# A change to a kernel

A Trainium2 kernel in raw Bass. Each change is traced through the code before it is run; then its result is given, and at the end why.

## The inputs

From the reference program:

~~~python
D_MODEL = 1024
BATCH = 1
SEQ = 256
DEPTH = 2
GRID_W = 64
CTX_LEN = 256
N_MOD = 9
RMS_EPS = 1e-6
GN_EPS = 1e-6
D_FF = 2816
NA_HEADS = 8
NA_HEAD_DIM = 64
NA_WIDTH = NA_HEADS * NA_HEAD_DIM
WIN_R = 8
WIN_C = 16
HY_WIDTH = D_MODEL - NA_WIDTH
HY_BANDS = 8
HY_EMB = 1 + 2 * HY_BANDS
HY_ORDER = 64
HY_TARGET = 1e-2
HY_FAST_PCT = 0.3
HY_SLOW_PCT = 1.5
EVEN_IN = 3 * NA_WIDTH + 3 * HY_WIDTH
EVEN_CAT = NA_WIDTH + HY_WIDTH
RET_HEADS = 4
RET_KEY_DIM = D_MODEL // RET_HEADS
RET_VAL_DIM = 2 * RET_KEY_DIM
RET_QK = RET_HEADS * RET_KEY_DIM
RET_V = RET_HEADS * RET_VAL_DIM
RET_IN = 2 * RET_QK + 2 * RET_V
RET_CHUNK = 128
ROPE_BASE = 10000.0
DEPTH_2 = 1
HEAD_DIM = 64
MIX_WIDTH = D_MODEL
N_HEADS = MIX_WIDTH // HEAD_DIM
N_HEADS_B = N_HEADS // 4
N_HEADS_A = N_HEADS - N_HEADS_B
WIDTH_A = N_HEADS_A * HEAD_DIM
WIDTH_B = N_HEADS_B * HEAD_DIM
DILATED_PATTERNS = ((128, 1), (512, 4), (2048, 16))
DIL_BLOCK = 128
MOBA_BLOCK = 256
MOBA_TOPK = 3
MOBA_QCHUNK = 64
def setup_inputs(seed=0):
    out = dict(first_inputs(seed))
    for name, value in second_inputs(seed + 1).items():
        if name != "x":
            out[name + "_2"] = value
    return out
def setup_inputs(seed=0):
    import zlib
    import numpy as np
    out = dict(_drawn_inputs(seed))
    spreads = {}
    factors = {'na_q_gain': 8.0,
     'na_k_gain': 8.0,
     'na_rpb': 8.0,
     'hy_conv_b': 8.0,
     'hy_fb1': 6.974,
     'hy_fb2': 6.078,
     'hy_fb3': 5.008,
     'hy_freq': 8.0,
     'g_out_b_2': 3.424,
     'g_cross_2': 8.0,
     'g_mem_2': 8.0,
     'g_ffn2_2': 3.884}
    for name, (base, spread) in spreads.items():
        noise = np.random.default_rng([zlib.crc32(name.encode()), seed]).standard_normal(out[name].shape)
        drawn = base * np.exp(spread * noise) if base else spread * noise
        out[name] = jnp.asarray(drawn.astype(out[name].dtype))
    for name, factor in factors.items():
        out[name] = (out[name] * factor).astype(out[name].dtype)
    return out
~~~

## The kernel

This version passes the check below. Parts that the changes do not touch are left out, as marked.

~~~python
import math
from contextlib import ExitStack
import numpy as np
import concourse.bass as bass
from concourse import mybir
ACT = mybir.ActivationFunctionType
ALU = mybir.AluOpType
AXX = mybir.AxisListType.X
F32 = mybir.dt.float32
F16 = mybir.dt.float16
P = 128
D = 1024
DC = D // P
SEQ = 256
# ... lines 15 to 27 left out
RET_HEADS = 4
KC_MAX = FC // 2
W_SCALE = 64.0
def shape_constants():
# ... lines 32 to 62 left out
    inv = np.stack([icos, isin], 0).reshape(2, 2, P, SEQ).transpose(2, 0, 1, 3)
# ... lines 64 to 91 left out
    return {n: np.ascontiguousarray(a, dtype=f) for n, a in dict(
        k_mats=mats, k_head_spread=head_spread, k_fwd=fwd, k_inv=inv, k_emb=emb.T, k_window=window, k_na_mask=na_mask,
        k_onehot=onehot, k_rel_mask=rel_mask, k_rope=rope, k_ret=ret).items()}
def program(nc, io, out):
    ctx = ExitStack()
    with ctx:
# ... lines 98 to 114 left out
        lg = sb("lg", [P, 2 * RET_HEADS])
        lgt = sb("lgt", [P, 8, 2 * RET_HEADS])
        inv = sb("inv", [P, SEQ])
# ... lines 118 to 126 left out
        PS = ctx.enter_context(nc.psum_tensor("PS", [P, 8, 512], F32))
# ... lines 128 to 192 left out
        lo_ready = sem("lo_ready")
        block_used = sem("block_used")
        units_drained = sem("units_drained")
# ... lines 196 to 226 left out
        rm_ready, rc_ready, rq_ready, rv_ready, ri_ready, rr_ready, rn_ready = (
            sem(n) for n in ("rm_ready", "rc_ready", "rq_ready", "rv_ready", "ri_ready", "rr_ready", "rn_ready"))
# ... lines 229 to 257 left out
        GEMMS = []
        def gemm(name, kind, w, kc, blocks, T, cols, rhs, parts=1, tok=False, dest=None, scale=1.0, gate=None, ffn=None, need=(), need_2=None, norm=None):
            g = dict(name=name, kind=kind, w=w, kc=kc, blocks=blocks, T=T, cols=cols, rhs=rhs, parts=parts, tok=tok,
                     dest=dest, scale=scale, gate=gate, ffn=ffn, units=blocks // parts, need=list(need), need_2=need_2, norm=norm, mods=0, m0=0, packed=name == "ret_g", late=None, N=T)
# ... lines 262 to 303 left out
        G["gr"] = gemm("ret_g", "store", w["ret_in"][0][:, 4096:], DC, 8, SEQ, 256, x_rhs, dest=gr)
# ... lines 305 to 336 left out
        def drained(g):
            return g["u0"] + g["units"]
# ... lines 339 to 375 left out
        def drained_chunk(g):
            return lambda c: (early_added, g["r"] + 1) if c == DC - 2 else (units_drained, g["u0"] + c // 2 + 1)
# ... lines 378 to 381 left out
        def gain_norm(name, wait, src=X, h=XH, l=XL, sq=SQ):
# ... lines 383 to 390 left out
        SUM_BANKS = [(2, 3)] * (RET_HEADS - 1) + [(5, 4)]
# ... lines 392 to 404 left out
        def _(sp):
# ... lines 406 to 425 left out
            for g in GEMMS:
                wv = g["w"].rearrange("(c p) n -> p c n", p=P)
                def pair(i, slot_free, g=g, wv=wv):
                    for k in range(2):
                        for t in range(2):
# ... lines 431 to 433 left out
                            elif g["cols"] == 256:
# ... lines 435 to 478 left out
                elif isinstance(g["cols"], list):
                    for i in range(n):
                        pair(i, split_before(i))
                elif begin < n:
# ... lines 483 to 486 left out
        def _(pe):
# ... lines 488 to 523 left out
            def pe_gemm(g, between={}):
# ... lines 525 to 531 left out
                def one(k, kp, pair, w, u, first=False, early=False):
                    if kp == 0 and not (isinstance(u, int) and u < 2):
                        pe.wait_ge(units_drained, u - 1)
# ... lines 535 to 547 left out
                    elif first and g["name"] == "mix_out":
# ... lines 549 to 553 left out
                    elif first and g["name"] == "even_out":
# ... lines 555 to 561 left out
                    elif first and g["norm"] is not None:
# ... lines 563 to 580 left out
                def turn_of(i, mods, first=False):
                    for b in range(2 * g["parts"]):
# ... lines 583 to 587 left out
                        elif mods:
# ... lines 589 to 617 left out
            def pe_kv(n):
# ... lines 619 to 621 left out
                if q == 0:
                    pe.wait_ge(units_drained, G["kc"]["u0"] + max(j - 1, 0))
# ... lines 624 to 643 left out
            def pe_attend(span, values_stored, fill=None):
                lo, hi = span
                for u in range(lo, hi + 3):
# ... lines 647 to 661 left out
                    if lo <= v < hi:
                        pe.wait_ge(probs_ready, v + 1)
                        if v == lo:
                            pe.wait_ge(units_drained, values_stored)
# ... lines 666 to 715 left out
            def filter_step(n):
# ... lines 717 to 725 left out
                elif n == 3:
# ... lines 727 to 739 left out
            gi = {g["name"]: g for g in GEMMS}
            pe_gemm(gi["ffn_0a_in"])
            pe_gemm(gi["ffn_0a_out"], {b: lambda b=b: filter_step(b) for b in range(5)} | {7: lambda: pe.wait_ge(filt_ready, 5)})
            pe_gemm(gi["even_u"])
            pe_gemm(gi["even_qk"])
# ... lines 745 to 758 left out
            pe_gemm(gi["even_v"], {0: turn_z})
# ... lines 760 to 762 left out
                ins = mm(PS[32 * (t % 4):32 * (t % 4) + 32, 4, :], head_sum[t], qk_square[:, t, :], start=(t < 4), stop=(t >= 4),
                         skip_group_check=True)
            ins.then_inc(qk_ms, 1)
            pe.wait_ge(dft_back, 32)
            pe.wait_ge(units_drained, drained(gi["even_v"]))
            spectrum(0)
            pe.wait_ge(qk_root, 1)
            pe.wait_ge(heads_back, 16)
            for half in range(2):
                for t in range(4 * half, 4 * half + 4):
                    if t >= 4:
                        pe.wait_ge(qk_ready, t - 3)
                    mm(PS[:, 1 + t % 4, :], head_spread[:, t, :], head_root[:, :], start=True, stop=True).then_inc(qk_rstd, 1)
                spectrum(1, range(2 * half, 2 * half + 2))
            pe.wait_ge(qk_ready, 8)
            pe.wait_ge(spec_copied, 8)
            def na_score(u):
                part, hp, tiles = NA_UNITS[u]
                if u >= 2:
                    pe.wait_ge(na_probs, NA_EXPS[u - 1])
                for qt in tiles:
                    for h in range(2):
                        rows, k0, q0 = slice(64 * h, 64 * h + 64), SEQ * part, SEQ * part + P * qt
                        ins = mm(PS[:, 4 + 2 * (u % 2) + h, k0 * qt:k0 * qt + BOTH - k0], na_q[rows, hp, q0:q0 + P], qk1[rows, 4 + hp, k0:BOTH],
                                 start=True, stop=True, skip_group_check=True)
                ins.then_inc(na_scores, 1)
            def na_turn(u):
                part, hp, tiles = NA_UNITS[u]
                for h in range(2):
                    pe.wait_ge(na_normed, 2 * u + h + 1)
                    if u >= 1:
                        pe.wait_ge(na_copied, 2 * (u - 1) + h + 1)
                    for i in range(4):
                        at = i if part == 0 else 2 * (i % 2) + i // 2
                        ins = turn(PS[:, 2 + h, P * at:P * at + P], na_p[:, 2 * (u % 2) + h, P * i:P * i + P], eye)
                    ins.then_inc(na_turned, 1)
            def na_values(u):
                part, hp, tiles = NA_UNITS[u]
                e, n = hp + 4 * part, P * len(tiles)
                pe.wait_ge(na_copied, 2 * u + 2)
                if e >= 2:
                    if e < 6:
                        pe.wait_ge(na_low, e - 1)
                    else:
                        pe.wait_ge(ot_lo, e - 5)
                for i in range(BOTH // n):
                    for h in range(2):
                        at = 64 * (2 * hp + h)
                        ins = mm(PS[64 * h:64 * h + 64, e % 2, P * tiles[0]:P * tiles[0] + n], V1[:, 2 * part + i, at:at + 64],
                                 probsT[:, h, n * i:n * i + n], start=(i == 0), stop=(i == BOTH // n - 1), skip_group_check=True)
                ins.then_inc(ot_turned if part else na_out, 1)
            pe.wait_ge(units_drained, drained(gi["even_v"]))
            for u in range(len(NA_UNITS) + 3):
                if u < len(NA_UNITS):
                    na_score(u)
                if u >= 3:
                    na_values(u - 3)
                if 2 <= u < len(NA_UNITS) + 2:
                    na_turn(u - 2)
            pe.wait_ge(y_ready, 4)
            pe.wait_ge(ot_lo, 4)
            for c in range(4):
                if c >= 2:
                    pe.wait_ge(hy_out, c - 1)
                for s in range(2):
                    for n in range(4):
                        ins = mm(PS[:, 2 + c % 2, SEQ * s:SEQ * s + SEQ], hy_spec[s][n][:, P * c:P * c + P], idft[:, n, :],
                                 start=(n == 0), stop=(n == 3), skip_group_check=True)
                ins.then_inc(inv_mm, 1)
            pe_gemm(gi["even_out"])
            pe_gemm(gi["ffn_0b_in"])
            pe_gemm(gi["ffn_0b_out"])
            pe_gemm(gi["ffn_1a_in"])
            pe_gemm(gi["ffn_1a_out"])
            pe_gemm(gi["ret_q"])
            pe_gemm(gi["ret_k"])
            def rotary(t):
                if t in (0, 8):
                    pe.wait_ge(units_drained, drained(gi["ret_q"] if t < 8 else gi["ret_k"]))
                if t >= 2:
# ... lines 843 to 849 stand in the diff
                        pe.wait_ge(rp_ready, n - 1)
                    for c in range(2):
# ... lines 852 to 857 stand in the diff
                for e in range(4):
                    for t in range(4):
                        ins = mm(PS[:, 6 + e // 2, SEQ * (e % 2):SEQ * (e % 2) + SEQ], Vr[:, t, 512 * h + P * e:512 * h + P * e + P],
                                 ret_p[:, 4 * (h % 2) + t, :], start=(t == 0), stop=(t == 3), skip_group_check=True)
                    ins.then_inc(ry_ready, 1)
            def ret_sum(h):
                for e in range(4):
                    pe.wait_ge(ryc_ready, 4 * h + e + 1)
                    ins = mm(PS[:, SUM_BANKS[h][0], 0:SEQ], ones, ret_y[:, 4 * (h % 2) + e, :], start=(e == 0), stop=(e == 3))
                ins.then_inc(rm_ready, 1)
            def ret_squares(h):
                for e in range(4):
# ... lines 870 to 882 stand in the diff
            rotary_pair(0)
# ... lines 884 to 891 stand in the diff
            pe_gemm(gi["ffn_2a_in"])
            pe_gemm(gi["ffn_2a_out"])
            pe_gemm(gi["mix_q"])
            pe.wait_ge(mem_loaded, 16 * 4)
            for c in range(DC):
                if c >= 2:
                    pe.wait_ge(mem_ready, c - 1)
                for t in range(2):
                    ins = turn(PS[:, 6 + c % 2, P * t:P * t + P], mem_tok[:, t, P * c:P * c + P], eye)
                ins.then_inc(mem_turned, 1)
            pe.wait_ge(rstd_held, LATE_AT[7] + 1)
            for t in range(2):
                ins = turn(PS[:, BANK_N + 1, P * t:P * t + P], RR[:, P * t:P * t + P], eye)
            ins.then_inc(rstd_turned, 1)
            pe_gemm(gi["mix_k"])
            pe_sums(MEM_NORM, range(DC))
            pe_gemm(gi["mix_v"], {0: lambda: pe_spread(MEM_NORM)})
            pe.wait_ge(units_drained, drained(gi["mix_k"]))
            pe.wait_ge(h_ready, HH0[MEM_NORM + 1])
            pe.wait_ge(xl_ready, H0[MEM_NORM + 1])
            def rel_sum(p):
                group = p // PAIRS_A
                pe.wait_ge(rel_held, p + 1)
                if p == PAIRS_A:
                    pe.wait_ge(rel_probs, 4 * PAIRS)
                ins = mm(PS[:, SUMS[group], 0:SEQ], ones, rel_sq[:, p % 2, :], start=(p in (0, PAIRS_A)),
                         stop=(p in (PAIRS_A - 1, PAIRS - 1)), skip_group_check=True)
                ins.then_inc(rel_summed, 1)
            done = 0
            for p in range(PAIRS + 1):
                if p < PAIRS:
                    if p:
                        pe.wait_ge(rel_probs, 4 * p)
                    for qt in range(2):
                        nk = P * (qt + 1)
                        for h in range(2):
                            rows = slice(64 * h, 64 * h + 64)
                            ins = mm(PS[:, 4 + h, P * qt:P * qt + nk], qk2[rows, p, P * qt:P * qt + P], qk2[rows, 8 + p, 0:nk],
                                     start=True, stop=True, skip_group_check=True)
                    ins.then_inc(rel_scores, 1)
                if p >= 2:
                    rel_sum(p - 2)
                for _ in range(2 if p < PAIRS else 0):
                    pe_kv(done)
                    done += 1
                if p >= 1:
                    if p == 1:
                        pe.wait_ge(units_drained, drained(gi["mix_v"]))
                    for h in range(2):
                        pe.wait_ge(rel_normed, 2 * (p - 1) + h + 1)
                        if p >= 2:
                            pe.wait_ge(rel_copied, 2 * (p - 2) + h + 1)
                        for i in range(3):
                            ins = turn(PS[:, 2 + h, P * i:P * i + P], rel_p[:, 2 * ((p - 1) % 2) + h, P * i:P * i + P], eye)
                        ins.then_inc(rel_turned, 1)
                for _ in range(2 if p < PAIRS - 1 else 1):
                    pe_kv(done)
                    done += 1
                if p >= 1:
                    pe.wait_ge(rel_copied, 2 * (p - 1) + 2)
                    if p >= 2:
                        pe.wait_ge(rel_held, p - 1)
                    for i in range(2):
                        for h in range(2):
                            at = 64 * (2 * (p - 1) + h)
                            ins = mm(PS[64 * h:64 * h + 64, 0, P * i:SEQ], V2[:, i, at:at + 64], rel_pT[:, h, SEQ * i:SEQ * i + SEQ - P * i],
                                     start=(i == 0), stop=(i == 1), skip_group_check=True)
                    ins.then_inc(rel_out, 1)
            rel_sum(PAIRS - 1)
            pe_gemm(gi["mix_out"])
            pe_gemm(gi["cross_q"])
            pe.wait_ge(units_drained, drained(gi["cross_q"]))
            pe_attend(CROSS, drained(gi["cross_q"]))
            pe.wait_ge(out_done, CROSS[1])
            pe_turn_out(O2, 2, range(8), 12)
            pe_gemm(gi["cross_out"])
            pe_gemm(gi["ffn_2b_in"])
            pe_gemm(gi["ffn_2b_out"])
            for c in range(DC):
                pe.wait_ge(h_ready, HH0[11] + c + 1)
# ... lines 972 to 976 left out
        def _(act):
# ... lines 978 to 1012 left out
            def act_gemm(g, after, between={}):
                n, T, u0 = g["blocks"] // 2, g["T"], g["u0"]
                def silu(i, k):
                    if g["late"] is not None:
                        bias = shift_out[:, k, 0:1] if g["N"] > T else 0.0
                        act.wait_ge(units_drained, u0 + k + 1 + 2 * i)
# ... lines 1019 to 1022 left out
                def hidden(i, k):
                    if g["late"] is not None:
                        act.wait_ge(hidden_ready, FC * LATE_FFNS.index(g["name"]) + k + 1 + 2 * i)
                    else:
                        act.wait_ge(units_drained, u0 + k + 1 + 2 * i)
# ... lines 1028 to 1104 left out
            def act_root(n):
                T = NORMS[n]["T"]
                act.wait_ge(inv_ready, n + 1)
                act.activation(root[:, 0:T // 4], inv[:, 0:T // 4], ACT.Sqrt, scale=float(D)).then_inc(root_ready, 1)
# ... lines 1109 to 1168 left out
            def filter_step(n):
# ... lines 1170 to 1172 left out
                elif n == 4:
# ... lines 1174 to 1184 left out
            def convolve(n):
                tile, dst = conv_tile(n)
                if n == 0:
                    act.wait_ge(units_drained, drained(G["u1"]))
# ... lines 1189 to 1201 left out
            def qk_squares():
                act.wait_ge(units_drained, drained(G["qk1"]))
# ... lines 1204 to 1209 left out
                    act.wait_ge(spec_mm, 4 * s + n + 1)
                    copy(hy_spec[s][n], PS[:, (5, 6, 7, 0)[n], :]).then_inc(spec_copied, 1)
                    if s == 0 and n == 1:
                        act.wait_ge(qk_inv, 1)
                        act.activation(head_root[:, :], head_inv[:, :], ACT.Sqrt).then_inc(qk_root, 1)
                        act.activation(warm[:, 0:1], mats[:, 1, 0:1], ACT.Exp)
            def na_exps(u):
                part, hp, tiles = NA_UNITS[u]
                act.wait_ge(na_max, u + 1)
                n = BOTH // len(tiles)
                for h in range(2):
                    for j in range(len(tiles)):
                        at = na_at + NA_EXPS[u] + h * len(tiles) + j
                        act.activation(na_p[:, 2 * (u % 2) + h, n * j:n * j + n], PS[:, 4 + 2 * (u % 2) + h, n * j:n * j + n], ACT.Exp,
                                       bias=stats[:, 0, at:at + 1], accum_out=stats[:, 1, at:at + 1]).then_inc(na_probs, 1)
            def na_copies(u):
                for h in range(2):
                    act.wait_ge(na_turned, 2 * u + h + 1)
                    if u >= 1:
                        act.wait_ge(*((na_out, u) if u <= NA_LAT else (ot_turned, u - NA_LAT)))
                    copy(probsT[:, h, :], PS[:, 2 + h, :]).then_inc(na_copied, 1)
            def na_hold(u):
                part, hp, tiles = NA_UNITS[u]
                if tiles[-1] == 1:
                    act.wait_ge(*((ot_turned, u - NA_LAT + 1) if part else (na_out, u + 1)))
                    back = PS[:, (hp + 4 * part) % 2, 0:SEQ].rearrange("p (q n) -> p q n", q=2)[:, :, ::-1]
                    copy(XH[:, hp, SEQ * part:SEQ * part + SEQ].rearrange("p (q n) -> p q n", q=2), back).then_inc(ot_hi if part else na_held, 1)
            for u in range(len(NA_UNITS) + 3):
                if u >= 3:
                    na_hold(u - 3)
                if 2 <= u < len(NA_UNITS) + 2:
                    na_copies(u - 2)
                if u < len(NA_UNITS):
                    na_exps(u)
            for c in range(4):
                act.wait_ge(hy_out, c + 1)
                copy(XH[:, 4 + c, :], hy_z[:, c, :]).then_inc(hy_hi, 1)
            run("even_out")
            run("ffn_0b_in")
            act.wait_ge(rel_vec, 1)
            act.dma_start(rel_dram, relvec[:, :]).then_inc(rel_stored, 16)
            run("ffn_0b_out", between={3: lg_step})
            run("ffn_1a_in")
            def decays(h):
                if h == 0:
                    act.wait_ge(ret_loaded, 32)
                    act.wait_ge(lg_ready, 1)
                else:
                    act.wait_ge(dec_ready, h)
                for n, (d, m) in enumerate(((h, 0), (RET_HEADS + h, 0), (h, 3), (RET_HEADS + h, 4))):
                    act.activation(ret_e[:, n, :], ret_k[:, m, :], ACT.Exp, scale=lg[:, d:d + 1]).then_inc(dec_exp, 1)
            run("ffn_1a_out", between={b: lambda h=b - 2: decays(h) for b in range(2, 2 + RET_HEADS)})
            run("ret_q")
            run("ret_k")
            run("ret_v")
            def gate(b):
                act.wait_ge(block_used, G["gr"]["w0"] + b + 1)
                act.activation(gr[:, 2 * b:2 * b + 2, :], PS[:, b % 2, :].rearrange("p (t n) -> p t n", t=2), ACT.Silu,
                               scale=1.0 / W_SCALE).then_inc(units_drained, 1)
            def outputs(h):
                if h == 0:
                    act.wait_ge(dec_ready, RET_HEADS)
                if h >= 2:
                    act.wait_ge(zl_ready, 4 * (h - 1))
                for e in range(4):
                    act.wait_ge(ry_ready, 4 * h + 2 * (e // 2) + 2)
                    copy(ret_y[:, 4 * (h % 2) + e, :], PS[:, 6 + e // 2, SEQ * (e % 2):SEQ * (e % 2) + SEQ]).then_inc(ryc_ready, 1)
            def ret_square(h):
                if h == 0:
                    act.wait_ge(rope_ready, 16)
                else:
                    act.wait_ge(rv_ready, h)
                for e in range(4):
                    act.wait_ge(rc_ready, 4 * h + e + 1)
                    act.activation(ret_sq[:, e, :], ret_y[:, 4 * (h % 2) + e, :], ACT.Square).then_inc(rq_ready, 1)
            def ret_root(h):
                act.wait_ge(ri_ready, h + 1)
                act.activation(root[:, :], inv[:, :], ACT.Sqrt).then_inc(rr_ready, 1)
            def gated(h):
                for e in range(4):
# ... lines 1290 to 1304 stand in the diff
            run("ret_out")
            run("ffn_1b_in")
            run("ffn_1b_out")
            run("ffn_2a_in")
            run("ffn_2a_out")
            run("mix_q")
            act.activation(warm[:, 1:2], mats[:, 1, 0:1], ACT.Sqrt)
            for c in range(DC):
                act.wait_ge(mem_turned, c + 1)
                copy(memX[:, c, :], PS[:, 6 + c % 2, 0:SEQ]).then_inc(mem_ready, 1)
            squares(MEM_NORM, range(DC))
            run("mix_k")
            act_root(MEM_NORM)
            run("mix_v", between={1: lambda: act_apply(MEM_NORM)})
            def kv_split(j):
                g, b = kv_next(j)
                split(g, b // 2, b % 2)
            def hold(p):
                act.wait_ge(rel_out, p + 1)
                if p >= 2:
                    act.wait_ge(rel_summed, p - 1)
                back = PS[:, 0, 0:SEQ].rearrange("p (q n) -> p q n", q=2)[:, :, ::-1]
                copy(rel_o[:, p, :].rearrange("p (q n) -> p q n", q=2), back)
                act.activation(rel_sq[:, p % 2, :].rearrange("p (q n) -> p q n", q=2), back, ACT.Square).then_inc(rel_held, 1)
            def copies(p):
                for h in range(2):
                    act.wait_ge(rel_turned, 2 * p + h + 1)
                    if p >= 1:
                        act.wait_ge(rel_out, p)
                    copy(rel_pT[:, h, :], PS[:, 2 + h, 0:3 * P]).then_inc(rel_copied, 1)
            def root_of(group):
                act.wait_ge(rel_inverse, group + 1)
                act.activation(rel_root[:, group, :], rel_inv[:, group, :], ACT.Sqrt).then_inc(rel_rooted, 1)
            for p in range(PAIRS):
                if p >= 2:
                    hold(p - 2)
                if p >= 1:
                    kv_split(p + 1)
                for h in range(2):
                    for qt in range(2):
                        act.wait_ge(rel_max, 2 * p + 2)
                        keys, n = slice(P * qt, P * qt + P * (qt + 1)), rel_at + 4 * p + 2 * h + qt
                        act.activation(rel_p[:, 2 * (p % 2) + h, keys], PS[:, 4 + h, keys], ACT.Exp, bias=stats[:, 0, n:n + 1],
                                       accum_out=stats[:, 1, n:n + 1]).then_inc(rel_probs, 1)
                if p >= 1:
                    copies(p - 1)
            hold(PAIRS - 2)
            act.activation(warm[:, 1:2], mats[:, 1, 0:1], ACT.Sqrt)
            root_of(0)
            copies(PAIRS - 1)
            for c in range(3):
                act.wait_ge(rel_scaled, c + 1)
                copy(XH[:, c, 0:SEQ], rel_o[:, c, :]).then_inc(ot_hi, 1)
                if c == 0:
                    hold(PAIRS - 1)
            for c in range(3, PAIRS_A):
                act.wait_ge(rel_pooled, c - 2)
                copy(XH[:, c, 0:SEQ], rel_o[:, c, :], col("g_out_a_2", c)).then_inc(ot_hi, 1)
            kv_split(PAIRS + 1)
            root_of(1)
            for c in range(PAIRS_A, PAIRS):
                act.wait_ge(rel_scaled, c - 2)
                copy(XH[:, c, 0:SEQ], rel_o[:, c, :]).then_inc(ot_hi, 1)
            run("mix_out")
            run("cross_q")
            act_attend(CROSS)
            act_turn_out(range(8), SEQ, 4)
            run("cross_out")
            run("ffn_2b_in")
            run("ffn_2b_out")
            for n in range(4):
                act.wait_ge(fin_turned, n + 1)
                copy(out_tok[:, n % 2, 512 * (n // 2):512 * (n // 2) + 512], PS[:, n, :]).then_inc(fin_copied, 1)
                if n >= 2:
                    act.wait_ge(fin_copied, n + 1)
                    act.dma_start(out[0, P * (n - 2):P * (n - 2) + P, :], out_tok[:, n - 2, :]).then_inc(stored, 16)
        @block.vector
        def _(dve):
            links = [0]
            def link(ins):
# ... lines 1385 to 1388 left out
            def inverse(dst, sums, n, done):
                link(ts(dst, sums, 1.0 / n, EPS, ALU.mult, ALU.add))
                dve.reciprocal(dst, dst).then_inc(done, 1)
# ... lines 1392 to 1433 left out
            def begin_mods(g):
# ... lines 1435 to 1440 left out
                elif g["mods"]:
                    for k in range(2):
                        mod_split(g["m0"], 0, k)
            def dve_gemm(g, after, between={}):
                n, T, u0, w0 = g["blocks"] // 2, g["T"], g["u0"], g["w0"]
                def product(i, k):
                    dve.wait_ge(silu_done, FC * g["ffn"] + k + 1 + 2 * i)
                    stt(ffn_g[:, k, 0:T], PS[:, 2 * k + 1, 0:T], 1.0 / W_SCALE, ffn_s[:, k, 0:T], ALU.mult, ALU.mult)\
                        .then_inc(units_drained, 1)
                def late_drain(i, k):
# ... lines 1451 to 1454 left out
                    stt(ffn_s[:, k, T:2 * T], PS[:, 2 * k, 0:T], 1.0 / W_SCALE, RR[:, :], ALU.mult, ALU.mult).then_inc(units_drained, 1)
# ... lines 1456 to 1463 left out
                def store(i, k):
                    dve.wait_ge(block_used, w0 + k + 1 + 2 * i)
                    if g["late"] is not None:
# ... lines 1467 to 1477 left out
                        ins.then_inc(units_drained, 1)
# ... lines 1479 to 1484 left out
                    ts(dst, src, g["scale"] / W_SCALE, None, ALU.mult).then_inc(units_drained, 1)
# ... lines 1486 to 1515 left out
                elif g["kind"] == "ffn":
# ... lines 1517 to 1548 left out
            def dve_resid(g, after, between={}):
# ... lines 1550 to 1558 left out
                for b in range(2, nb + 1):
                    while u < 3 and g["done"][u] <= b - 2:
                        dve.wait_ge(block_used, g["w0"] + g["done"][u] + 1)
                        add(u).then_inc(units_drained, 1)
# ... lines 1563 to 1581 left out
                add(3, (1,)).then_inc(units_drained, 1)
# ... lines 1583 to 1588 left out
            def dve_inverse(n):
                q = NORMS[n]["T"] // 4
                dve.wait_ge(ms_ready, n + 1)
                dve.reciprocal(inv[:, 0:q], PS[:, BANK_N, 0:q]).then_inc(inv_ready, 1)
# ... lines 1593 to 1660 left out
            def filter_step(n):
# ... lines 1662 to 1674 left out
                elif n == 3:
# ... lines 1676 to 1726 left out
            inverse(head_inv[:, :], PS[:, 4, :], 64, qk_inv)
# ... lines 1728 to 1732 left out
                    to, qk, root_t = (a.rearrange("p (q n) -> p q n", q=4) for a in (to, qk, root_t))
                    to = to[:, :, ::-1]
                stt(to, qk, gain, root_t, ALU.mult, ALU.mult).then_inc(qk_ready, 1)
            def na_weigh(u):
                part, hp, tiles = NA_UNITS[u]
                n, w = BOTH // len(tiles), len(tiles)
                for h in range(2):
                    at = na_at + NA_EXPS[u] + h * w
                    dve.wait_ge(na_probs, NA_EXPS[u] + (h + 1) * w)
                    link(dve.reciprocal(stats[:, 2, at:at + w], stats[:, 1, at:at + w]))
                    for j in range(w):
                        part_p = na_p[:, 2 * (u % 2) + h, n * j:n * j + n]
                        ins = ts(part_p, part_p, stats[:, 2, at + j:at + j + 1], None, ALU.mult)
                    ins.then_inc(na_normed, 1)
            def na_rest(u):
                part, hp, tiles = NA_UNITS[u]
                if tiles[-1] == 1:
                    dve.wait_ge(*((ot_hi, hp + 1) if part else (na_held, hp + 1)))
                    xl, xh = (a[:, hp, SEQ * part:SEQ * part + SEQ].rearrange("p (q n) -> p q n", q=2) for a in (XL, XH))
                    back = PS[:, (hp + 4 * part) % 2, 0:SEQ].rearrange("p (q n) -> p q n", q=2)[:, :, ::-1]
                    tt(xl, back, xh, ALU.subtract).then_inc(ot_lo if part else na_low, 1)
            dve.wait_ge(nab_ready, 16)
            for u in range(len(NA_UNITS) + 3):
                if u < len(NA_UNITS):
                    part, hp, tiles = NA_UNITS[u]
                    dve.wait_ge(na_scores, u + 1)
                    banks = slice(4 + 2 * (u % 2), 6 + 2 * (u % 2))
                    if part == 0:
                        first = 4 * hp + tiles[0]
                        link(tt(PS[:, banks, 0:SEQ], PS[:, banks, 0:SEQ], na_bias[:, first:first + 3:2, :], ALU.add))
                    at = na_at + NA_EXPS[u]
                    scores = PS[:, banks, :].rearrange("p h (j n) -> p h j n", j=len(tiles))
                    dve.tensor_reduce(stats[:, 0, at:at + 2 * len(tiles)].rearrange("p (h j) -> p h j", h=2), scores, AXX, ALU.max,
                                      negate=True).then_inc(na_max, 1)
                if 1 <= u < len(NA_UNITS) + 1:
                    na_weigh(u - 1)
                if u >= 3:
                    na_rest(u - 3)
            for c in range(5):
                if c < 4:
                    dve.wait_ge(inv_mm, c + 1)
                    link(stt(hy_tmp[:, c % 2, :], hy_z[:, c, :], col("hy_bias", c), PS[:, 2 + c % 2, :], ALU.mult, ALU.add))
                    tt(hy_z[:, c, :], hy_tmp[:, c % 2, :], hy_x0[:, c, :], ALU.mult).then_inc(hy_out, 1)
                if c >= 1:
                    dve.wait_ge(hy_hi, c)
                    tt(XL[:, 3 + c, :], hy_z[:, c - 1, :], XH[:, 3 + c, :], ALU.subtract).then_inc(hy_lo, 1)
            run("even_out")
            run("ffn_0b_in")
            mod_finish(32, 54, [(1, 0)], [(0, 8), (1, 2)], [])
            run("ffn_0b_out", between={3: lg_step})
            run("ffn_1a_in")
            mod_finish(54, MOD_BLOCKS, [(1, 1), (1, 2)], [(1, 8)], [(1, 5)])
            run("ffn_1a_out")
            run("ret_q")
            run("ret_k")
            def rotary(t):
                x = qr[:, t, :] if t < 8 else kr[:, t - 8, 0:SEQ]
                dve.wait_ge(rope_mm, t + 1)
                link(tt(rope_t[:, 2 + t % 2, :], PS[:, 4 + t % 2, 0:SEQ], rope[:, 2 * (t % 2) + 1, :], ALU.mult))
                dve.wait_ge(rope_cos, t + 1)
                tt(x, rope_t[:, t % 2, :], rope_t[:, 2 + t % 2, :], ALU.add).then_inc(rope_ready, 1)
            def decayed(h):
                for t in range(4):
                    dve.wait_ge(rs_ready, 4 * h + t + 1)
                    stt(ret_p[:, 4 * (h % 2) + t, :], PS[:, 4 + t % 2, 0:SEQ], 0.0625, decay[:, 4 * h + t, :], ALU.mult, ALU.mult)\
                        .then_inc(rp_ready, 1)
            def centre(h):
                dve.wait_ge(rm_ready, h + 1)
                for e in range(4):
                    y = ret_y[:, 4 * (h % 2) + e, :]
                    stt(y, PS[:, SUM_BANKS[h][0], 0:SEQ], -1.0 / 512, y, ALU.mult, ALU.add).then_inc(rc_ready, 1)
            def gated(h):
                dve.wait_ge(units_drained, G["gr"]["u0"] + 2 * h + 2)
                for e in range(5):
                    if e < 4:
                        y = ret_y[:, 4 * (h % 2) + e, :]
                        dve.wait_ge(rn_ready, 4 * h + e + 1)
                        tt(y, y, gr[:, 4 * h + e, :], ALU.mult).then_inc(rz_ready, 1)
                    if e >= 1:
                        n = 4 * h + e - 1
# ... lines 1813 to 1827 stand in the diff
            rotary_pair(0)
            run("ret_v", between={b: lambda b=b: rotary_pair(b + 1) for b in range(7)})
            dve.wait_ge(dec_ready, RET_HEADS)
            decayed(0)
            run("ret_g", between={b: lambda b=b: head_step(b) for b in range(8)})
            gated(RET_HEADS - 1)
            at = (N_MOD + 6) * DC
            shift, shift_hi, shift_lo = modT[:, at:at + DC, 0:1], XH[:, :, SEQ:SEQ + 1], XL[:, :, SEQ:SEQ + 1]
            link(dve.tensor_copy(shift_hi, shift))
            tt(shift_lo, shift, shift_hi, ALU.subtract)
            run("ret_out")
            run("ffn_1b_in")
            run("ffn_1b_out")
            run("ffn_2a_in")
            run("ffn_2a_out")
            run("mix_q")
            run("mix_k")
            dve.wait_ge(rstd_turned, 1)
            link(dve.tensor_copy(rstd_col[:, :], PS[:, BANK_N + 1, 0:SEQ].rearrange("p (t n) -> p t n", t=2)[:, :, 0]))
            dve_inverse(MEM_NORM)
            run("mix_v", between={1: lambda: dve_apply(MEM_NORM)})
            def kv_store(j):
                g, b = KV[j]
                src, dst = kv_stored(j)
                dve.wait_ge(block_used, g["w0"] + b + 1)
                ts(dst, src, 1.0 / W_SCALE, None, ALU.mult).then_inc(units_drained, 1)
            def kv_split(j):
                g, b = kv_next(j)
                split(g, b // 2, b % 2)
            def group_inverse(group):
                dve.wait_ge(rel_summed, (PAIRS_A, PAIRS)[group])
                inverse(rel_inv[:, group, :], PS[:, SUMS[group], 0:SEQ], (768, 256)[group], rel_inverse)
            def scaled(c):
                group = c // PAIRS_A
                dve.wait_ge(rel_rooted, group + 1)
                stt(rel_o[:, c, :], rel_o[:, c, :], col("g_out_a_2", c), rel_root[:, group, :], ALU.mult, ALU.mult).then_inc(rel_scaled, 1)
            def low(c):
                dve.wait_ge(ot_hi, 4 + c + 1)
                if 3 <= c < PAIRS_A:
                    ins = stt(XL[:, c, 0:SEQ], rel_o[:, c, :], col("g_out_a_2", c), XH[:, c, 0:SEQ], ALU.mult, ALU.subtract)
                else:
                    ins = tt(XL[:, c, 0:SEQ], rel_o[:, c, :], XH[:, c, 0:SEQ], ALU.subtract)
                ins.then_inc(ot_lo, 1)
            dve.wait_ge(rel_back, 16 * 16)
            for p in range(PAIRS):
                dve.wait_ge(rel_scores, p + 1)
                link(tt(PS[:, 4:6, 0:3 * P], PS[:, 4:6, 0:3 * P], rel_bias[:, 2 * p:2 * p + 2, :], ALU.add))
                for qt in range(2):
                    n = rel_at + 4 * p + qt
                    dve.tensor_reduce(stats[:, 0, n:n + 3:2], PS[:, 4:6, P * qt:P * qt + P * (qt + 1)], AXX, ALU.max,
                                      negate=True).then_inc(rel_max, 1)
                if p >= 1:
                    kv_store(p - 1)
                    kv_split(p + 1)
                for h in range(2):
                    n = rel_at + 4 * p + 2 * h
                    dve.wait_ge(rel_probs, 4 * p + 2 * h + 2)
                    link(dve.reciprocal(stats[:, 2, n:n + 2], stats[:, 1, n:n + 2]))
                    for qt in range(2):
                        part = rel_p[:, 2 * (p % 2) + h, P * qt:P * qt + P * (qt + 1)]
                        ins = ts(part, part, stats[:, 2, n + qt:n + qt + 1], None, ALU.mult)
                    ins.then_inc(rel_normed, 1)
            group_inverse(0)
            scaled(0)
            scaled(1)
            low(0)
            scaled(2)
            for c in range(1, 4):
                low(c)
            group_inverse(1)
            low(4)
            low(5)
            kv_store(PAIRS - 1)
            scaled(6)
            scaled(7)
            low(6)
            low(7)
            kv_split(PAIRS + 1)
            run("mix_out")
            run("cross_q")
# ... lines 1908 to 1913 left out
        def _(pool):
# ... lines 1915 to 1926 left out
            for n, name in enumerate(("ret_logit_f", "ret_logit_b")):
                src = bass.AP(tensor=io[name].tensor, offset=0, ap=[[0, P], [1, RET_HEADS]])
                pool.dma_start(lg[:, RET_HEADS * n:RET_HEADS * n + RET_HEADS], src).then_inc(lg_loaded, 16)
# ... lines 1930 to 1987 left out
            for h in range(RET_HEADS):
# ... lines 1989 to 1996 left out
            for t in range(16):
                x = qr[:, t, :] if t < 8 else kr[:, t - 8, 0:SEQ]
                pool.wait_ge(units_drained, drained(G["qr"] if t < 8 else G["kr"]))
# ... lines 2000 to 2002 left out
            for h in range(RET_HEADS):
# ... lines 2004 to 2039 left out
~~~

## The check

Each version is built for the chip and then run in the instruction-level simulator with its race detector on. The run must end, and the outputs must be finite and agree with the reference within bounds. A version can fail by a data race, a semaphore race, a deadlock, NaN or inf, wrong values, a read of memory that it has not written, or a refusal by the build. The simulator fills memory that was never written with NaN and refuses most reads of bytes that still belong to an earlier tile. The race detector takes semaphore waits and drains, with what follows from them, as order. Queue order serves between TensorE's matmuls and transposes, except in the row-tile case below; on another engine it does not order a compute instruction's write after an earlier compute instruction's read, whatever the distance. It also counts as data races, when nothing orders them, two engines on one PSUM bank and 32-partition quadrant, reads included; two matmuls from different row tiles of one tiling mode into one bank and quadrant; and two Pool instructions in which different Q7 cores both read or both write the same 16 partitions, the cores being counted from each operand's start partition. A wait on an engine's compute instruction covers its earlier compute instructions. Most reads of SBUF or PSUM bytes last written under another tensor's name are refused, padding included.

## Change 1, to the kernel above

~~~diff
--- before.py
+++ after.py
@@ -843,7 +843,7 @@
                     pe.wait_ge(rope_ready, t - 1)
                 src = qr[:, t, :] if t < 8 else kr[:, t - 8, 0:SEQ]
                 mm(PS[:, 4 + t % 2, 0:SEQ], rot, src, start=True, stop=True).then_inc(rope_mm, 1)
-            def retain(h):
+            def ret_scores(h):
                 for t in range(4):
                     n = 4 * h + t
                     if n >= 2:
@@ -852,6 +852,7 @@
                         ins = mm(PS[:, 4 + t % 2, 0:SEQ], kr[:, 2 * h + c, P * t:P * t + P], qr[:, 2 * h + c, :],
                                  start=(c == 0), stop=(c == 1))
                     ins.then_inc(rs_ready, 1)
+            def ret_values(h):
                 pe.wait_ge(rp_ready, 4 * h + 4)
                 if h:
                     pe.wait_ge(ryc_ready, 4 * h)
@@ -870,13 +871,17 @@
                     pe.wait_ge(rq_ready, 4 * h + e + 1)
                     ins = mm(PS[:, SUM_BANKS[h][1], 0:SEQ], ones, ret_sq[:, e, :], start=(e == 0), stop=(e == 3))
                 ins.then_inc(rv_ready, 1)
-            def head_step(h):
-                if h:
-                    ret_sum(h - 1)
-                if h < RET_HEADS:
-                    retain(h)
-                if h:
-                    ret_squares(h - 1)
+            def head_step(b):
+                h = b // 2
+                if b % 2 == 0 and h + 1 < RET_HEADS:
+                    ret_scores(h + 1)
+                    ret_sum(h)
+                    ret_values(h + 1)
+                    ret_squares(h)
+                if b == 2 * RET_HEADS - 3:
+                    ret_sum(RET_HEADS - 1)
+                if b == 2 * RET_HEADS - 2:
+                    ret_squares(RET_HEADS - 1)
             def rotary_pair(b):
                 rotary(2 * b)
                 rotary(2 * b + 1)
@@ -884,8 +889,10 @@
             pe_gemm(gi["ret_v"], {b: lambda b=b: rotary_pair(b + 1) for b in range(7)})
             pe.wait_ge(rope_ready, 16)
             pe.wait_ge(units_drained, drained(gi["ret_v"]))
-            head_step(0)
-            pe_gemm(gi["ret_g"], {2 * h + 1: lambda h=h: head_step(h + 1) for h in range(RET_HEADS)})
+            ret_scores(0)
+            ret_values(0)
+            pe_gemm(gi["ret_g"], {b: lambda b=b: head_step(b) for b in range(7)})
+            pe.wait_ge(units_drained, drained(gi["ret_g"]))
             pe_gemm(gi["ret_out"])
             pe_gemm(gi["ffn_1b_in"])
             pe_gemm(gi["ffn_1b_out"])
@@ -1290,15 +1297,18 @@
                     act.wait_ge(rz_ready, 4 * h + e + 1)
                     copy(ZH[4 * h + e], ret_y[:, 4 * (h % 2) + e, :]).then_inc(zh_ready, 1)
             def head_step(b):
+                h = b // 2
                 gate(b)
-                if b % 2:
-                    h = b // 2 + 1
-                    ret_square(h - 1)
-                    if h < RET_HEADS:
-                        outputs(h)
-                    ret_root(h - 1)
-                elif b:
-                    gated(b // 2 - 1)
+                if b % 2 == 0 and h + 1 < RET_HEADS:
+                    ret_square(h)
+                    outputs(h + 1)
+                    ret_root(h)
+                elif b % 2 and h + 1 < RET_HEADS:
+                    gated(h)
+                if b == 2 * RET_HEADS - 3:
+                    ret_square(RET_HEADS - 1)
+                if b == 2 * RET_HEADS - 2:
+                    ret_root(RET_HEADS - 1)
             outputs(0)
             run("ret_g", between={b: lambda b=b: head_step(b) for b in range(8)})
             gated(RET_HEADS - 1)
@@ -1813,15 +1823,17 @@
                         dve.wait_ge(zh_ready, n + 1)
                         tt(ZL[n], ret_y[:, 4 * (h % 2) + e - 1, :], ZH[n], ALU.subtract).then_inc(zl_ready, 1)
             def head_step(b):
-                if b % 2:
-                    h = b // 2 + 1
-                    centre(h - 1)
-                    if h < RET_HEADS:
-                        decayed(h)
-                    dve.wait_ge(rv_ready, h)
-                    inverse(inv[:, :], PS[:, SUM_BANKS[h - 1][1], 0:SEQ], 512, ri_ready)
-                elif b:
-                    gated(b // 2 - 1)
+                h = b // 2
+                if b % 2 == 0:
+                    if h + 1 < RET_HEADS:
+                        decayed(h + 1)
+                        centre(h)
+                    dve.wait_ge(rv_ready, h + 1)
+                    inverse(inv[:, :], PS[:, SUM_BANKS[h][1], 0:SEQ], 512, ri_ready)
+                elif h + 1 < RET_HEADS:
+                    gated(h)
+                if b == 2 * RET_HEADS - 3:
+                    centre(RET_HEADS - 1)
             def rotary_pair(b):
                 rotary(2 * b)
                 rotary(2 * b + 1)
~~~

### Trace

1. Hunks in order.
   - PE: `retain` becomes `ret_scores` (banks 4/5, `rs_ready`) and `ret_values` (banks 6/7, `ry_ready`).
   - PE `head_step(b)`: b=0,2,4 run scores(h+1), sum(h), values(h+1), squares(h). b=5 runs sum(3) and b=6 runs squares(3).
   - PE calls: scores(0) and values(0) come before `ret_g`, between keys are 0..6, and a wait for `drained(ret_g)` is added.
   - ACT `head_step`: every b runs `gate(b)`. Even b<6 adds square(h), outputs(h+1), root(h); b=1,3,5 adds gated(h); b=5 adds square(3); b=6 adds root(3).
   - DVE `head_step`: b=0,2,4 run decayed(h+1), centre(h), inverse(h). b=6 runs inverse(3), b=1,3,5 run gated(h), and b=5 ends with centre(3).

2. Is every head covered once? Scores and values: 0, then 1, 2, 3. Sums, squares, centres, inverses and roots: 0..3 each. Gated: 0, 1, 2, plus the trailing `gated(RET_HEADS - 1)` on both engines. Semaphore totals stay at 16 for `rs/rp/ry/ryc/rc/rq/rn/rz/zh/zl` and at 4 for `rm/rv/ri/rr`. At b=7, PE has no key and DVE has h=3 with `h + 1 < RET_HEADS` false, so only ACT's gate(7) runs.

3. First trip, deadlock question. ACT does outputs(0), then gate(0), which waits on `block_used` w0+1. Does PE run between-step 0 after block 0? The body of `pe_gemm` is left out. In the passing code, PE's key 1 held `ret_squares(0)`, whose `rq_ready` came from ACT after gate(1), so that step had to follow block 1. The same hook places step 0 after block 0.
   - PE scores(1): n=4..7 wait `rp_ready` 3, 4, 5, 6; DVE's decayed(1) supplies 5 and 6 from `rs_ready` 5 and 6.
   - PE sum(0) waits `ryc_ready` 1..4, given by outputs(0).
   - DVE centre(0) waits `rm_ready` 1, then ACT square(0) gets `rc_ready` 1..4.
   - PE values(1) waits `rp_ready` 8 and `ryc_ready` 4, both met without ACT's square.
   - PE squares(0) waits `rq_ready` 1..4, then DVE inverse(0) and ACT root(0). No cycle.

4. Trip b=1. ACT gate(1), then gated(0); DVE gated(0) waits `units_drained` u0+2, raised by gates 0 and 1. Those wrote `gr` rows 0..3, exactly what `gr[:, 4 * h + e, :]` reads. The multiply also needs `rn_ready` 1..4. The producer's lines are left out, but its input root(0) was issued at b=0.

5. Middle trip b=2. ACT outputs(2) overwrites `ret_y` half 0 and waits `zl_ready` 4. That comes from DVE gated(0) at b=1, which itself waited for `zh_ready`. PE's sum(0) read is behind `rm_ready` 1. For outputs(3) at b=4, `zl_ready` 8 comes from gated(1) at b=3. Both order and progress hold.

6. Does decayed(2) overwrite `ret_p` half 0 while values(0) reads it? DVE waited `rv_ready` 1 at b=0, and squares(0) follows values(0) and values(1) on PE, whose matmuls complete in program order by the Trainium skill's TensorE page. decayed(3) on half 1 is behind `rv_ready` 2 in the same way.

7. Bank 2: sum(1) starts at PE b=2 while centre(0) may read. sum(1) waits `ryc_ready` 5, from outputs(1), which ACT issues after square(0) waited `rc_ready` 4. The activation's wait thus carries all four centre reads. sum(2) repeats this with 9 and 8.

8. Bank 3: squares(1) against inverse(0). squares(1) waits `rq_ready` 5; square(1) waited `rc_ready` 5, and centre(1) comes after inverse(0) on DVE. A wait on an engine's compute instruction covers its earlier compute instructions, so the PSUM read is finished. squares(2) has the same chain.

9. Banks 4 and 5 for head 3. sum(3) writes bank 5, last holding scores t=1,3. values(3) had already waited `rp_ready` 16, so every decayed read is over. squares(3) in bank 4 is behind the same wait. centre(3) reads bank 5 after `rm_ready` 4, and inverse(3) reads bank 4 after `rv_ready` 4; neither engine meets an active writer.

10. Banks 6/7: values(h+1) waits `ryc_ready` 4(h+1), so all of head h was copied. outputs waits 4h+2 for bank 6 and 4h+4 for bank 7, when both groups of that bank are complete. The new adjacency of sum between scores and values touches bank 2 only.

11. `ret_sq` has one set of four. square(1), square(2), square(3) wait `rv_ready` 1, 2, 3, raised after PE read the previous set. For square(0), `rope_ready` 16 is retained.

12. `inv` and `root`. inverse(h+1) writes `inv` after root(h) read it: DVE's gated(h) lies between and waits `rn_ready` 4h+4. This relies on rn following root, whose lines are left out; the relative order inverse, gated, inverse is that of the old code. root(3) at b=6 follows gated(2), at b=5. root(h+1) overwrites `root` after `ri_ready` h+2, behind that same gated(h).

13. Last trips, deadlock question. At b=5 ACT runs gate(5), gated(2), square(3); DVE runs gated(2), centre(3); PE runs sum(3) with `ryc_ready` 16 from outputs(3) at b=4. centre(3) does not depend on square(3), so square(3) gets `rc_ready` 13..16. At b=6 PE's squares(3) gets `rq_ready` 16, DVE inverse(3) gets `rv_ready` 4, ACT root(3) gets `ri_ready` 4. None needs block 7. Block 7 then runs, gate(7) raises u0+8, and PE's new wait is met.

14. `units_drained` race? Gates are the ACT increments. PE waited `drained(ret_v)` before `ret_g`, and now waits for all eight before `ret_out`, so DVE's later increments cannot mix with gate(7). The new wait also frees banks 0/1 for `ret_out`.

15. Do earlier writes hit aliased storage? `ZH`/`ZL` declarations are left out. gated(h) still depends on `rv_ready` h+1, issued after scores(h+1) and values(h+1), as before; the last `ret_g` blocks already ran beside gated(0) earlier. Weight-split code around the hooks is also left out; nothing printed shows a dependency specific to even b.

16. Weighing: no printed line gives a fault. The riskiest access is sum(h+1) rewriting bank 2 right after the next scores, closed by `pe.wait_ge(ryc_ready, 4 * h + e + 1)` together with ACT's square before outputs. The remaining doubt is in the unseen gemm hooks. The forecast is a pass.

Verdict before the run: it passes the check (chance of passing: 87 in 100).

### Result

The version passed the check. It also gave the right result on a Trainium2 chip.

## Why change 1 passed

A near version failed with a data race:

~~~text
PsumBankConflict: PSUM bank conflict (core 0): PE WRITE(PS) and the earlier Activation READ(PS) both use PSUM bank 1, partitions 0-31, and nothing orders them: the earlier instruction is Activation instruction #870 and engine PE is only synchronized with Activation instructions through #869.
Prior Instruction I-14306 : ACT Activation wait:S[block_used]>=130 out=[dt.float32@arena_set+9728:[[29184, 128], [1, 512]]] in=[dt.float32@PS_set+512:[[4096, 128], [1, 512]], 0, 0.015625, 0] func=ActivationFunctionType.Silu  update:S[units_drained]++1
[cut]
~~~

From that version to this one:

~~~diff
--- before.py
+++ after.py
@@ -893,4 +893,5 @@
             ret_values(0)
             pe_gemm(gi["ret_g"], {b: lambda b=b: head_step(b) for b in range(7)})
+            pe.wait_ge(units_drained, drained(gi["ret_g"]))
             pe_gemm(gi["ret_out"])
             pe_gemm(gi["ffn_1b_in"])
~~~

The weak spot is the handover from `ret_g` to `ret_out`. The last gate on ACT, gate(7), reads `PS[:, b % 2, :]`, which is bank 1, and raises `units_drained`.

Before the change, PE ended `ret_g` with `ret_squares(3)`. Its `rq_ready` wait is met by `ret_square(3)`, which ACT issued after gate(7), so PE was ordered behind that read. Now ACT runs `ret_square(3)` at b=5 and PE runs `ret_squares(3)` at b=6, so that wait no longer covers gate(7).

`pe.wait_ge(units_drained, drained(gi["ret_g"]))` restores the order. Its target is all eight gates.

The near version lacks only this line. Its message names an ACT Silu reading `PS_set+512` (512 fp32 into the row, bank 1), scale 0.015625 = 1/64, with a `units_drained` increment: the form of a gate, and likely gate(7). It is instruction #870, while PE is synchronized only through #869. The printed lines do not settle which instruction #869 is: `ret_root(3)` is the one printed between gates 6 and 7, but the body of `act_gemm` is left out. The PE write is likely one of `ret_out`; the message does not print it.

The rule is in the message and the PSUM skill page: two engines on one bank and quadrant need an order.

The trace in hindsight. Step 14 decided it, in one clause: the new wait "also frees banks 0/1 for `ret_out`". The near run shows that the clause was needed.

Step 15 is false where it says "the last ret_g blocks already ran beside gated(0) earlier": in the old code `gated(0)` ran at b=2, after gate(2), and the last even step, b=6, held `gated(2)`.

Step 16 is false in naming as riskiest "sum(h+1) rewriting bank 2": the access left open without the added wait is gate(7)'s read of bank 1. The bank 2 order does hold, through `ryc_ready` 5 after `rc_ready` 4.

Steps 3, 4, 12 and 15 rested partly on left-out lines (gemm hooks, the `rn_ready` producer, the aliasing of `ZH` and `ZL`); the pass settles those doubts for the checker.

To carry over. When work interleaved with a matmul's blocks is moved earlier, check which wait ordered the next matmul's PSUM writes after the last block's read, since a later stage's semaphore may have covered it only by its place in the queue.
